# A change to a kernel

A Trainium2 kernel in Tile. Each change is traced through the code before it is run; then its result is given, and at the end why.

## The inputs

From the reference program:

~~~python
D_MODEL = 1024
BATCH = 1
SEQ = 1024
DEPTH = 1
CHUNK = 64
MIX_WIDTH = D_MODEL
POOL_WIDTH = D_MODEL // 2
POOL_GROUPS = 4
POOL_GROUP_DIM = POOL_WIDTH // POOL_GROUPS
POOL_WINDOWS = (2, 4, 8, 16)
GDN_WIDTH = MIX_WIDTH - POOL_WIDTH
GDN_HEADS = 4
GDN_HEAD_DIM = GDN_WIDTH // GDN_HEADS
CONV_WIDTH = 4
D_FF = 4 * D_MODEL
EPS = 1e-6
IN_WIDTH = POOL_WIDTH + 4 * GDN_WIDTH + 2 * GDN_HEADS
kernel_name = "hybrid_pool_gdn_trunk"
_drawn_inputs = setup_inputs
def setup_inputs(seed: int = 0) -> dict:
    key = jax.random.key(seed)
    ks = jax.random.split(key, 16)
    nrm = jax.random.normal
    H, Dh = GDN_HEADS, GDN_HEAD_DIM
    x = nrm(ks[0], (BATCH, SEQ, D_MODEL), jnp.float32)
    norm_mix = 1.0 + 0.02 * nrm(ks[1], (DEPTH, D_MODEL), jnp.float32)
    w_in = nrm(ks[2], (DEPTH, D_MODEL, IN_WIDTH), jnp.float32) * D_MODEL ** -0.5
    conv_w = nrm(ks[3], (DEPTH, CONV_WIDTH, 3 * GDN_WIDTH), jnp.float32) * CONV_WIDTH ** -0.5
    w_pool = nrm(ks[4], (DEPTH, POOL_GROUPS, POOL_GROUP_DIM, POOL_GROUP_DIM), jnp.float32) * POOL_GROUP_DIM ** -0.5
    pool_scale = 1.0 + 0.1 * nrm(ks[5], (DEPTH, POOL_WIDTH), jnp.float32)
    a_log = jnp.log(jax.random.uniform(ks[6], (DEPTH, H), jnp.float32, 1.0, 16.0))
    dt = jnp.exp(jax.random.uniform(ks[7], (DEPTH, H), jnp.float32, math.log(1e-3), math.log(1e-1)))
    dt_bias = dt + jnp.log(-jnp.expm1(-dt))
    gdn_norm = 1.0 + 0.02 * nrm(ks[8], (DEPTH, Dh), jnp.float32)
    w_out = nrm(ks[9], (DEPTH, MIX_WIDTH, D_MODEL), jnp.float32) * MIX_WIDTH ** -0.5
    norm_mlp = 1.0 + 0.02 * nrm(ks[10], (DEPTH, D_MODEL), jnp.float32)
    w_up = nrm(ks[11], (DEPTH, D_MODEL, D_FF), jnp.float32) * D_MODEL ** -0.5
    w_down = nrm(ks[12], (DEPTH, D_FF, D_MODEL), jnp.float32) * D_FF ** -0.5
    norm_final = 1.0 + 0.02 * nrm(ks[13], (D_MODEL,), jnp.float32)
    return {"x": x, "norm_mix": norm_mix, "w_in": w_in, "conv_w": conv_w, "w_pool": w_pool,
            "pool_scale": pool_scale, "a_log": a_log, "dt_bias": dt_bias, "gdn_norm": gdn_norm,
            "w_out": w_out, "norm_mlp": norm_mlp, "w_up": w_up, "w_down": w_down,
            "norm_final": norm_final}
def setup_inputs(seed=0):
    import zlib
    import numpy as np
    out = dict(_drawn_inputs(seed))
    spreads = {}
    factors = {'norm_mix': 3.284,
     'gdn_norm': 20.044,
     'norm_mlp': 11.431,
     'norm_final': 20.313,
     'pool_scale': 2.874}
    for name, (base, spread) in spreads.items():
        noise = np.random.default_rng([zlib.crc32(name.encode()), seed]).standard_normal(out[name].shape)
        drawn = base * np.exp(spread * noise) if base else spread * noise
        out[name] = __import__('jax').numpy.asarray(drawn.astype(out[name].dtype))
    for name, factor in factors.items():
        out[name] = (out[name] * factor).astype(out[name].dtype)
    return out
~~~

## The kernel

This version passes the check below. Parts that the changes do not touch are left out, as marked.

~~~python
from contextlib import ExitStack
import concourse.bass as bass
import concourse.tile as tile
from concourse import mybir
from concourse._compat import with_exitstack
F32 = mybir.dt.float32
F32R = mybir.dt.float32r
F16 = mybir.dt.float16
AF = mybir.ActivationFunctionType
ALU = mybir.AluOpType
PSUM = bass.MemoryType.PSUM
P = 128
D = 1024
S = 1024
FF = 4096
KT = D // P
NT = S // P
NH = 4
HALF = 512
CH = HALF // P
EPS = 1e-6
@with_exitstack
def hybrid_trunk(ctx, tc, x, norm_mix, w_in, conv_w, w_pool, pool_scale, a_log, dt_bias,
                 gdn_norm, w_out, norm_mlp, w_up, w_down, norm_final, out):
    nc = tc.nc
    V, A, G, T = nc.vector, nc.scalar, nc.gpsimd, nc.tensor
# ... lines 27 to 40 left out
    x2, out2 = x[0], out[0]
    w_in2, w_out2, w_up2, w_down2 = w_in[0], w_out[0], w_up[0], w_down[0]
    def opened(**kw):
        c = tc.tile_pool(**kw)
        return c, c.__enter__()
    def close(c):
        c.__exit__(None, None, None)
    const = ctx.enter_context(tc.tile_pool(name="const", bufs=1))
    ws = ctx.enter_context(tc.tile_pool(name="ws", bufs=2))
    big = ctx.enter_context(tc.tile_pool(name="big", bufs=9))
    psa = ctx.enter_context(tc.tile_pool(name="psa", bufs=2, space=PSUM))
    def acc_bank():
        return psa.tile([P, HALF], F32, name="acc", tag="acc")
    def big_tile(nm, shape, dt=F32):
        return big.tile([P] + shape, dt, name=nm, tag="big")
    xin = {}
    def load_x(i):
        xin[i] = []
        for j in range(2):
            t = big_tile("xin", [2, D])
            for e in range(2):
                r0 = (CH * i + 2 * j + e) * P
                nc.sync.dma_start(out=t[:, e, :], in_=x2[r0:r0 + P, :])
            xin[i].append(t)
    ident = const.tile([P, P], F32, name="ident")
    G.memset(ident, 1.0)
    G.affine_select(ident, ident, pattern=[[-1, P]], compare_op=ALU.is_equal, fill=0.0, base=0, channel_multiplier=1)
    mhalf = const.tile([P, 4], F32, name="mhalf")
    G.memset(mhalf, -0.5)
    gpc, gp = opened(name="gp", bufs=1, side="right")
    psgc, psg = opened(name="psg", bufs=6, space=PSUM)
    upc, upp = opened(name="up", bufs=1)
    cvc, cvp = opened(name="cv", bufs=2, side="right")
    def turned(nm, *srcs):
        n = sum(src.shape[0] for src in srcs)
        rows = cvp.tile([n, P], F32, name=f"r{nm}", tag="cy")
        r0 = 0
        for src in srcs:
            nc.sync.dma_start(out=rows[r0:r0 + src.shape[0]], in_=src)
            r0 += src.shape[0]
        return rows, const.tile([P, n], F32, name=nm)
    def turn_rows(rows, cols):
        n = cols.shape[-1]
        pc = work_bank()
        T.transpose(pc[:, :n], rows, ident[:n, :n])
        A.copy(cols, pc[:, :n])
    def work_bank():
        return psg.tile([P, HALF], F32, name="bank", tag="bank")
# ... lines 89 to 91 left out
    last = {}
    def split_w(src, shape, eng, hp=None, ht="wh", lt="wl", bufs=5, rp=None, rbufs=3):
        raw = (rp or ws).tile(shape, F32, name="raw", tag="raw", bufs=rbufs)
        last["load"] = nc.sync.dma_start(out=raw, in_=src)
        hp = hp or ws
        hi = hp.tile(shape, F32R, name=ht, tag=ht, bufs=bufs)
        lo = hp.tile(shape, F32R, name=lt, tag=lt, bufs=bufs)
        A.copy(hi, raw)
        eng.tensor_tensor(lo, raw, hi.bitcast(F32), op=ALU.subtract)
        return hi, lo
    def mm3(acc, wh, wl, mh, ml, first, last, goes_on=False):
        T.matmul(acc, wh, mh, first, False, goes_on)
        T.matmul(acc, wh, ml, False, False, goes_on)
        T.matmul(acc, wl, mh, False, last, goes_on)
    def mm3_steps(acc, wh, wl, mh, ml, first, last):
        T.matmul(acc, wh, mh, start=first, stop=False)
        yield
        T.matmul(acc, wh, ml, start=False, stop=False)
        yield
        T.matmul(acc, wl, mh, start=False, stop=last)
        yield
    def rsqrt(s):
        n = s.shape[-1]
        last["rsqrt"] = G.tensor_tensor(s, s, mhalf[:, :n], op=ALU.pow)
    def rms_rstd(src, junk, st):
        A.activation(junk, src, AF.Square, accum_out=st)
        V.tensor_scalar(st, st, 1.0 / D, EPS, op0=ALU.mult, op1=ALU.add)
        rsqrt(st)
    def rms_tokens(src, xn):
        st = ws.tile([P, 1], F32, name="st", tag="st", bufs=4)
        rms_rstd(src, xn, st)
        V.tensor_scalar(xn, src, st, None, op0=ALU.mult)
    def turn(xs, k, pt, js=range(4)):
        for j in js:
            T.transpose(pt[:, j * P:(j + 1) * P], xs[j][:, k * P:(k + 1) * P], ident)
    def weigh(pt, k, hi, lo, nw):
        A.activation(hi, pt, AF.Copy, scale=nw[:, k:k + 1])
        last["lo"] = V.scalar_tensor_tensor(lo, pt, nw[:, k:k + 1], hi, op0=ALU.mult, op1=ALU.subtract)
    def u_part(i, q):
        return [upp.tile([P, 4, HALF], F32R, name=f"u{m}{i}", tag=f"u{m}", bufs=2) for m in "hl"]
    def norm_u(i):
        xs = []
        for j in range(2):
            xn = big_tile("xn", [2, D])
            for e in range(2):
                rms_tokens(xin[i][j][:, e, :], xn[:, e, :])
                xs.append(xn[:, e, :])
# ... lines 139 to 141 left out
    banks = [acc_bank() if k < 2 else work_bank() for k in range(KT)]
    for j in range(4):
        for k in range(KT):
            turn(xs, k, banks[k], [j])
    for q in range(2):
        th, tl = u_part(0, q)
        for k in range(4):
            weigh(banks[4 * q + k], 4 * q + k, th[:, k, :], tl[:, k, :], nmix)
            u[0][0].append(th[:, k, :])
            u[0][1].append(tl[:, k, :])
    wv = w_in2.rearrange("(k p) c -> p k c", p=P)
    def in_weights(col, eng):
        return [split_w(wv[:, 2 * b:2 * b + 2, col:col + 256], [P, 2, 256], eng) for b in range(4)]
    first_weights = in_weights(512 + 512, G)
    ready = ExitStack()
    for what in ("load", "rsqrt", "lo"):
        ready.enter_context(tc.issue_after(last[what].ins))
    rows, cols = turned("cols", conv_w[0].rearrange("i (t p) -> (i t) p", p=P),
                        pool_scale[0].rearrange("(k p) -> k p", p=P), gdn_norm,
                        norm_mlp[0].rearrange("(k p) -> k p", p=P))
    pscale, gnorm, nmlp = cols[:, 48:52], const.tile([P, 1], F32, name="gnorm"), cols[:, 53:61]
    alog_b = const.tile([P, NH], F32, name="alog_b")
# ... lines 164 to 172 stand in the diff
    V.tensor_scalar(alog_b, alog_b, -1.0, None, op0=ALU.mult)
# ... lines 174 to 197 stand in the diff
        G.memset(m3[:, :, b:2 * b], -1.0)
        G.affine_select(m3, m3, pattern=[[-2 * b, nb], [0, 2 * b]], compare_op=ALU.is_ge, fill=0.0, base=0,
                        channel_multiplier=1)
# ... lines 201 to 213 stand in the diff
        flags[name] = T.now + after
    def start(g):
        strands.append([g, T.now])
    def advance():
        for st in strands:
            if isinstance(st[1], str):
                if st[1] not in flags:
                    continue
                st[1] = flags[st[1]]
            if st[1] <= T.now:
                try:
                    r = next(st[0])
                    st[1] = r if isinstance(r, str) else T.now + r
                except StopIteration:
                    strands.remove(st)
                return True
        return False
    def run(dense):
        for r in dense:
            until = T.now + (r if isinstance(r, float) else 0.0)
            while T.now < until or isinstance(r, str) and not flags.get(r, T.now + 1) <= T.now:
                if not advance():
                    T.now += 0.1
            while advance():
                pass
    def finish():
        while strands:
            if not advance():
                T.now += 0.1
# ... lines 243 to 249 stand in the diff
            T.matmul(pa[:16], wab[:, k, :], lo[k], start=False, stop=(k == KT - 1))
        abT = cvp.tile([16, HALF], F32, name="abT", tag="cy")
        A.copy(abT, pa[:16])
        yield 1.5
# ... lines 254 to 262 stand in the diff
        beta, kds, egl, eg, neg = (small(nm, keep=True) for nm in ("beta", "kds", "egl", "eg", "neg"))
        V.tensor_tensor(ga, ab[:, :, 0:4], dtb_b.unsqueeze(1).broadcast_to(sm), op=ALU.add)
        V.tensor_scalar(gs, ga, -1.0, None, op0=ALU.mult)
        V.tensor_tensor(gs, ga, gs, op=ALU.max)
        A.activation(ge, gs, AF.Exp, scale=-1.0)
        V.tensor_scalar(gu, ge, 1.0, None, op0=ALU.add)
        V.tensor_scalar(gs, gu, -1.0, None, op0=ALU.add)
        V.tensor_tensor(gs, ge, gs, op=ALU.subtract)
        V.reciprocal(gr, gu)
        V.tensor_tensor(gs, gs, gr, op=ALU.mult)
        A.activation(gu, gu, AF.Ln)
        V.tensor_tensor(gu, gu, gs, op=ALU.add)
        V.tensor_scalar(ga, ga, 0.0, None, op0=ALU.max)
        V.tensor_tensor(ga, ga, gu, op=ALU.add)
        V.tensor_tensor(ga, ga, alog_b.unsqueeze(1).broadcast_to(sm), op=ALU.mult)
        V.tensor_copy(g_hi, ga)
        V.tensor_tensor(g_lo, ga, g_hi, op=ALU.subtract)
        A.activation(ge, ab[:, :, 4:8], AF.Exp, scale=-1.0)
        V.tensor_scalar(ge, ge, 1.0, None, op0=ALU.add)
        V.reciprocal(beta, ge)
        yield 6.0
        pg = work_bank()
        n = CH * NH
        for o, w in ((0, u_r), (n, ones_r), (2 * n, upto_r)):
            for first, g in ((True, g_hi), (False, g_lo)):
                T.matmul(pg[:, o:o + n], w, g.rearrange("p c h -> p (c h)"), start=first, stop=not first)
        A.activation(kds, pg[:, 0:n].rearrange("p (c h) -> p c h", h=NH), AF.Exp)
        V.tensor_tensor(kds, kds, beta, op=ALU.mult)
        A.activation(egl, pg[:, n:2 * n].rearrange("p (c h) -> p c h", h=NH), AF.Exp)
        A.activation(eg, pg[:, 2 * n:3 * n].rearrange("p (c h) -> p c h", h=NH), AF.Exp)
        V.tensor_scalar(neg, eg, -1.0, None, op0=ALU.mult)
        res[i] = g_hi, g_lo, beta, kds, egl, eg, neg
        done(f"gates{i}", 1.5)
    def conv_silu(i, acc, t, dst):
        cr = cvp.tile([P, 3 + HALF], F32, name="cr", tag="cr")
        if i == 0:
            V.memset(cr[:, 0:3], 0.0)
        else:
            V.tensor_copy(cr[:, 0:3], chalo[:, t, :])
        A.copy(cr[:, 3:], acc)
        if i == 0:
            V.tensor_copy(chalo[:, t, :], cr[:, HALF:HALF + 3])
        cy = cvp.tile([P, HALF], F32, name="cy", tag="cy")
        tap = [cols[:, e * 12 + t:e * 12 + t + 1] for e in range(4)]
        A.activation(cy, acc, AF.Copy, scale=tap[3])
        for e in range(3):
            V.scalar_tensor_tensor(cy, cr[:, e:e + HALF], tap[e], cy, op0=ALU.mult, op1=ALU.add)
        A.activation(dst, cy, AF.Tanh, scale=0.5)
        V.scalar_tensor_tensor(dst, dst, 1.0, cy, op0=ALU.add, op1=ALU.mult)
    def pool_group(i, acc, g, dst):
        w = 2 << g
        W = 16 + HALF
        pr = cvp.tile([P, W], F32, name="pr", tag="cr")
        if i == 0:
            V.memset(pr[:, 0:16], 0.0)
        else:
            V.tensor_copy(pr[:, 0:16], phalo[:, g, :])
        A.copy(pr[:, 16:], acc)
        if i == 0:
            V.tensor_copy(phalo[:, g, :], pr[:, HALF:HALF + 16])
        cur, n = pr, 1
        while n < w:
            nxt = cvp.tile([P, W], F32, name="nxt", tag="cy")
            V.tensor_copy(nxt[:, 0:n], cur[:, 0:n])
            V.tensor_tensor(nxt[:, n:], cur[:, n:], cur[:, :W - n], op=ALU.add)
# ... lines 328 to 334 stand in the diff
            o = 32
        V.scalar_tensor_tensor(pr[:, o:], cur[:, o:], 1.0 / w, pr[:, o:], op0=ALU.mult, op1=ALU.subtract)
        wr = cvp.tile([P, P], F32, name="wr", tag="wr", bufs=1)
        nc.sync.dma_start(out=wr, in_=w_pool[0, g])
        wgh = cvp.tile([P, P], F32R, name="wgh", tag="wgh", bufs=1)
        wgl = cvp.tile([P, P], F32R, name="wgl", tag="wgl", bufs=1)
        V.tensor_copy(wgh, wr)
        V.tensor_tensor(wgl, wr, wgh, op=ALU.subtract)
        ph = cvp.tile([P, HALF], F32R, name="ph", tag="ph", bufs=1)
        pl = cvp.tile([P, HALF], F32R, name="pl", tag="pl", bufs=1)
        A.copy(ph, pr[:, 16:])
        V.tensor_tensor(pl, pr[:, 16:], ph, op=ALU.subtract)
        yield 8.0 + g
        pp = work_bank()
        mm3(pp, wgh, wgl, ph, pl, True, True)
        A.activation(dst, pp, AF.Copy, scale=pscale[:, g:g + 1])
        done(f"p{i}{g}", 1.5)
    qT, kT, vT, zT, pT = {}, {}, {}, {}, {}
    COL = {"q": (512, qT), "k": (1024, kT), "v": (1536, vT), "z": (2048, zT), "p": (0, pT)}
    def project(i, what, eng, between=None):
        c0, dst = COL[what]
        hi, lo = u[i]
        dst[i] = big_tile(f"{what}T", [NH, HALF])
        for j in range(2):
# ... lines 359 to 361 left out
            wt = first_weights if i == 0 and what == "k" and j == 0 else in_weights(col, eng)
            acc = [acc_bank(), acc_bank()]
            for q in range(2):
                if i == 1 and what == "k" and j == 0:
                    yield f"u1{q}"
                for t in range(2):
                    for k in range(4 * q, 4 * q + 4):
                        wh, wl = (m[:, k % 2, t * P:(t + 1) * P] for m in wt[k // 2])
                        yield from mm3_steps(acc[t], wh, wl, hi[k], lo[k], k == 0, k == KT - 1)
                    if q == 0:
                        continue
                    h = 2 * j + t
                    d = dst[i][:, h, :]
                    if what == "p":
                        start(pool_group(i, acc[t], h, d))
                    elif what == "z":
                        A.activation(d, acc[t], AF.Tanh, scale=0.5)
                        V.scalar_tensor_tensor(d, d, 1.0, acc[t], op0=ALU.add, op1=ALU.mult)
                    else:
                        conv_silu(i, acc[t], "qkv".index(what) * 4 + h, d)
                if i == 0 and what == "p" and j == 1:
                    done(f"u0{q}")
        done(f"{what}{i}", 6.0)
# ... lines 385 to 387 left out
    hs = [P, NH, P]
    def bc(m):
        return m.unsqueeze(1).broadcast_to(hs)
    def bcol(m):
        return m.unsqueeze(2).broadcast_to(hs)
    def flat(m):
        return m.rearrange("p h c -> p (h c)")
    def gt(nm, bufs=1, dt=F32, shape=hs, tag=None):
        return gp.tile(shape, dt, name=nm, tag=tag or nm, bufs=bufs)
    def bank():
        return work_bank().rearrange("p (h c) -> p h c", h=NH)
    def mm(acc, lhsT, rhs, start=True, stop=True):
        for h in range(NH):
            T.matmul(acc[:, h, :], lhsT[:, h, :], rhs[:, h, :], start=start, stop=stop)
    def tr(acc, src):
        for h in range(NH):
            T.transpose(acc[:, h, :], src[:, h, :], ident)
    def squares(src, acc):
        junk = gt("junk", dt=F16, shape=[P, P])
        for h in range(NH):
            A.activation(junk, src[:, h, :], AF.Square, accum_out=acc[:, h:h + 1])
    def of_half(m, c):
        return m[c // CH][:, :, (c % CH) * P:(c % CH + 1) * P]
    def prepare(c, r):
        g_hi, g_lo, beta, kds, egl, eg, neg = (m[:, c % CH, :] for m in gts[c // CH])
        rh, rl = gt("rh", dt=F32R), gt("rl", dt=F32R)
        for dst, gg in ((rh, g_hi), (rl, g_lo)):
            for h in range(NH):
                A.activation(dst[:, h, :], upto, AF.Copy, scale=gg[:, h:h + 1].bitcast(F32))
        yield 2.0 * SLACK
        pd, pk = bank(), bank()
        T.matmul(pd, u_r, flat(rh), start=True, stop=False)
        T.matmul(pd, u_r, flat(rl), start=False, stop=True)
# ... lines 421 to 423 left out
        G.tensor_tensor(dec, dec, bc(upto), op=ALU.mult)
        ds = gt("ds", tag="rh")
        G.tensor_tensor(ds, dec, bc(ident), op=ALU.subtract)
        rk = gt("rk", 2, shape=[P, NH])
        squares(pk, rk)
        V.tensor_scalar(rk, rk, 4 * EPS, None, op0=ALU.add)
        rsqrt(rk)
        kn = gt("kn")
        V.tensor_tensor(kn, pk, bcol(rk), op=ALU.mult)
        yield KHOP
        pn = bank()
        tr(pn, kn)
        knT = gt("knT", 2)
        A.copy(knT, pn)
        kd = gt("kd", 2)
        G.tensor_tensor(kd, kn, bcol(kds), op=ALU.mult)
        yield 1.2 * SLACK
        pm = bank()
        mm(pm, knT, knT)
        m = gt("m")
        for h in range(NH):
            V.scalar_tensor_tensor(m[:, h, :], pm[:, h, :], beta[:, h:h + 1], ds[:, h, :], op0=ALU.mult, op1=ALU.mult)
        m1, m2 = gt("m1", 2, F16), gt("m2", 2, F16)
        V.tensor_copy(m1, m)
        G.tensor_tensor(m2, m, m1, op=ALU.subtract)
        V.tensor_tensor(m1, m1, bc(ident_h), op=ALU.add)
        r.update(m1=m1, m2=m2, kd=kd, egl=egl, beta=beta, knT=knT, dec=dec, eg=eg, neg=neg)
        done(f"prepared{c}", 2.5 * SLACK)
    def query(c, r):
        qc = of_half(qT, c)
        sq = gt("sq")
        A.activation(sq, qc, AF.Square)
        yield 1.0 * SLACK
        pa, ps = bank(), work_bank()
        mm(pa, r["knT"], qc)
        for h in range(NH):
            T.matmul(ps[:, h:h + 1], sq[:, h, :], ones_c, start=True, stop=True)
        at = gt("at", 2)
# ... lines 462 to 468 left out
    def invert(c, r):
# ... lines 470 to 472 left out
        V.tensor_tensor(b0, m1, bc(lev[0]), op=ALU.mult)
        V.tensor_tensor(tt, b0, bc(ident_h), op=ALU.add)
        yield 1.0 * SLACK
        pt = bank()
# ... lines 477 to 480 left out
        for l in range(1, 7):
            bl = gt("bl", 2, F16)
# ... lines 483 to 488 left out
            pt, ptt = bank(), bank()
# ... lines 490 to 498 left out
    def correct(c, r):
# ... lines 500 to 505 left out
        V.tensor_tensor(ee, bc(ident), pe, op=ALU.subtract)
        yield 1.0 * SLACK
        p1 = bank()
        mm(p1, ee, tt)
        hh = gt("hh", dt=F16)
        V.tensor_tensor(hh, p1, tt, op=ALU.add)
# ... lines 512 to 519 left out
        V.tensor_tensor(ti, p2, tt, op=ALU.add)
        v = gt("v")
        A.activation(v, pv, AF.Copy, scale=0.5)
# ... lines 523 to 525 left out
    def scan(c, r):
# ... lines 527 to 536 left out
        py = bank()
# ... lines 538 to 566 left out
        on = po if old is not None else gt("on", tag="w")
        V.tensor_tensor(on, po, bcol(so), op=ALU.mult)
        done(f"scan{c}", 1.0)
        yield 4.0 * SLACK
        pt = bank()
        tr(pt, on)
        A.activation(of_half(qT, c), pt, AF.Copy, scale=gnorm)
# ... lines 574 to 604 left out
    def second_u(xs):
        for q in range(2):
            yield f"u0{q}"
            th, tl = u_part(1, q)
            for k in range(4):
                pt = work_bank()
# ... lines 611 to 617 left out
    ht, pools = [], {}
    def load_h(i):
        for j in range(2):
            t = big_tile("h", [2, D])
            for e in range(2):
                r0 = (CH * i + 2 * j + e) * P
                nc.sync.dma_start(out=t[:, e, :], in_=x2[r0:r0 + P, :])
            ht.extend([t[:, 0, :], t[:, 1, :]])
    def wout_weights(n, ks):
        return [split_w(wov[:, k, n * HALF:(n + 1) * HALF], [P, HALF], V,
                        *((pools["wo"], "woh", "wol", 4) if k >= 4 else ())) for k in ks]
    def gate_out(t):
        i, cs = t // CH, (t % CH) * P
        o = qT[i][:, :, cs:cs + P]
        G.tensor_tensor(o, o, zT[i][:, :, cs:cs + P], op=ALU.mult)
    def out_split(t):
        i, cs = t // CH, (t % CH) * P
        mh = pools["mo"].tile([P, KT, P], F32R, name="mh", tag="mh")
        ml = pools["mo"].tile([P, KT, P], F32R, name="ml", tag="ml")
        for o, src in ((0, pT), (4, qT)):
            A.copy(mh[:, o:o + 4, :], src[i][:, :, cs:cs + P])
            V.tensor_tensor(ml[:, o:o + 4, :], src[i][:, :, cs:cs + P], mh[:, o:o + 4, :], op=ALU.subtract)
        return mh, ml
    def out_proj(t, n, wt, bank, parts=None):
        mh, ml = parts or out_split(t)
        acc = bank()
        for k in range(KT):
            wh, wl = wt[k]
            yield from mm3_steps(acc, mh[:, k, :], ml[:, k, :], wh, wl, k == 0, k == KT - 1)
        hsl = ht[t][:, n * HALF:(n + 1) * HALF]
        V.tensor_tensor(hsl, acc, hsl, op=ALU.add)
    def gated(ts):
        for t in ts:
# ... lines 651 to 655 left out
    def late_cols():
        yield 4.0
        turn_rows(rows, cols)
        V.tensor_scalar(gnorm, cols[:, 52:53], 0.5, None, op0=ALU.mult)
    def conv_done():
        for g in range(NH):
            yield f"p1{g}"
        close(cvc)
        pools["moc"], pools["mo"] = opened(name="mo", bufs=2, side="right")
        start(gated(range(CH)))
    def dense():
        start(late_cols())
        yield from project(0, "k", G)
# ... lines 669 to 677 left out
        yield from project(1, "k", G)
        start(gates(1, *u[1], gts))
        yield from project(1, "q", G)
        yield from project(1, "v", G)
        yield from project(1, "p", G)
        yield from project(1, "z", G, conv_done)
        yield "g0"
        parts = out_split(0)
        wt[0] = wout_weights(0, range(4))
        close(upc)
        pools["woc"], pools["wo"] = opened(name="wo", bufs=2)
        wt[0] += wout_weights(0, range(4, KT))
        load_h(0)
        for n in range(2):
            if n:
                wt[1] = wout_weights(1, range(KT))
            for t in range(CH):
                if not n:
                    yield f"g{t}"
                yield from out_proj(t, n, wt[n], acc_bank, parts)
                parts = None
        load_h(1)
        start(gated(range(CH, NT - 1)))
        for t in range(CH, NT - 1):
            yield f"g{t}"
            yield from out_proj(t, 1, wt[1], acc_bank)
    def norm_v(i, j):
        xn = big_tile("xn2", [2, D])
        for e in range(2):
            rms_tokens(ht[CH * i + 2 * j + e], xn[:, e, :])
# ... lines 708 to 712 left out
    close(pools["moc"])
    close(gpc)
    pools["moc"], pools["mo"] = opened(name="mo2", bufs=2)
    parts = out_split(NT - 1)
    TH, TL = {}, {}
    u2c, u2p = opened(name="u2", bufs=1, side="right", reuse_waits="tile")
    ub = [P, 4, HALF]
    for i in (1, 2):
        TH[i], TL[i] = (u2p.tile(ub, F32R, name=f"t{m}{i}") for m in "hl")
    R = {21: u2p.tile(ub, F32, name="r21", tag="r21"), 11: big_tile("r11", [4, HALF])}
    w2c, w2p = opened(name="w2", bufs=4, side="right", reuse_waits="tile")
    def whole(g):
        for _ in g:
            pass
    def turn_first(xs):
        for k in range(KT):
            pt = acc_bank() if k < 2 else work_bank()
            turn(xs, k, pt)
            i, j = (1, k) if k < 4 else (2, k - 4)
            weigh(pt, k, TH[i][:, j, :], TL[i][:, j, :], nmlp)
            A.activation(R[11 if k < 4 else 21][:, j, :], pt, AF.Copy, scale=nmlp[:, k:k + 1])
    turn_first(xs)
    whole(out_proj(NT - 1, 1, wt[1], acc_bank, parts))
    wt[0] = [split_w(wov[:, k, :HALF], [P, HALF], V, *((w2p, "w2h", "w2l", 4, w2p, 6) if k >= 4 else (None, "wh", "wl", 5)))
             for k in range(KT)]
    whole(out_proj(4, 0, wt[0], work_bank))
    whole(out_proj(5, 0, wt[0], work_bank))
    ys = norm_v(1, 0)
    whole(out_proj(6, 0, wt[0], work_bank))
    whole(out_proj(7, 0, wt[0], work_bank))
    ys += norm_v(1, 1)
    close(pools["moc"])
# ... lines 745 to 760 stand in the diff
            j = k % 4
            A.activation(R[12 if k < 4 else 22][:, j, :], pt, AF.Copy, scale=nmlp[:, k:k + 1])
# ... lines 763 to 778 stand in the diff
        A.copy(hi, src)
        V.tensor_tensor(lo, src, hi.bitcast(F32), op=ALU.subtract)
        return hi, lo
    raws, tmp, made2 = {}, {}, set()
    def up_load(p):
        raws[p] = big_tile("wu", [KT, 256])
        nc.sync.dma_start(out=raws[p], in_=wuv[:, :, p * 256:(p + 1) * 256])
    def up_ready(p, i):
        r = raws[p]
        a11, a12, a21, a22 = r[:, :4, :P], r[:, 4:, :P], r[:, :4, P:], r[:, 4:, P:]
        if i == 1:
            G.tensor_tensor(a21, a21, a22, op=ALU.add)
        if i == 6:
            G.tensor_tensor(a11, a21, a11, op=ALU.subtract)
        src = {1: a11, 2: a12, 3: a12, 4: a22, 5: a21, 6: a11, 7: a11}[i]
        if i == 7:
            G.tensor_tensor(a11, a22, a11, op=ALU.subtract)
        out = split(src, [P, 4, P], ws, "wh", "wl", 5)
        made2.add((p, i))
# ... lines 798 to 807 stand in the diff
            m[{1: "a", 6: "b", 5: "c"}[i]] = work_bank()
        acc = m[{1: "a", 2: "a", 6: "b", 7: "b", 4: "b", 5: "c", 3: "c"}[i]]
        for j in range(4):
# ... lines 811 to 835 stand in the diff
        order += [(p, i) for i in (1, 6, 2, 7, 5, 4, 3)]
    LEAD = 2
    first = {}
    for n, e in enumerate(order):
        if e != "turn" and e[0] not in first:
            first[e[0]] = n
    ready = {}
    todo = [e for e in order if e != "turn"]
    loaded = done_n = 0
    def get_ready(upto):
        nonlocal done_n, loaded
        while done_n < min(upto, len(todo)):
            p, i = todo[done_n]
            while loaded <= min(p + 1, NPAIR - 1):
                up_load(loaded)
                loaded += 1
            ready[(p, i)] = up_ready(p, i)
            done_n += 1
    used = 0
    for e in order:
        if e == "turn":
            turn_second(ys)
            continue
        get_ready(used + 1 + LEAD)
        up_product(*e, ready.pop(e))
        used += 1
# ... lines 862 to 965 stand in the diff
_OUTS = [((1, 1024, 1024), 'float32')]
def kernel(**inputs):
    import numpy as _np
    import concourse.bacc as _bacc
    import concourse.tile as _tile
    from concourse import mybir as _mybir
    from concourse.bass_utils import run_bass_kernel_spmd as _run
    nc = _bacc.Bacc("TRN2", target_bir_lowering=False, num_devices=1)
    arrays, args = {}, []
    for name in _INS:
        a = _np.ascontiguousarray(inputs[name])
        arrays[f"in_{name}_dram"] = a
        args.append(nc.dram_tensor(f"in_{name}_dram", a.shape, _mybir.dt.from_np(a.dtype), kind="ExternalInput").ap())
    for i, (shape, dtype) in enumerate(_OUTS):
        dt = _mybir.dt.from_np(_np.dtype(dtype))
        args.append(nc.dram_tensor(f"out_{i}_dram", shape, dt, kind="ExternalOutput").ap())
    with _tile.TileContext(nc, schedule_with_timeline_sim=True) as tc:
# ... lines 983 to 986 left out
~~~

## The check

Each version is built for the chip and then run in the instruction-level simulator with its race detector on. The run must end, and the outputs must be finite and agree with the reference within bounds. A version can fail by a data race, a semaphore race, a deadlock, NaN or inf, wrong values, a read of memory that it has not written, or a refusal by the build. The simulator fills memory that was never written with NaN and refuses most reads of bytes that still belong to an earlier tile. Tile gives a tile its slot at its first write; tiles of one tag take their slots in the order in which the code first writes them, while other ready work may be reordered; a deadlock over slots is found when the kernel is built. The race detector takes semaphore waits and drains, with what follows from them, as order. Queue order serves between TensorE's matmuls and transposes, except in the row-tile case below; on another engine it does not order a compute instruction's write after an earlier compute instruction's read, whatever the distance. It also counts as data races, when nothing orders them, two engines on one PSUM bank and 32-partition quadrant, reads included; two matmuls from different row tiles of one tiling mode into one bank and quadrant; and two Pool instructions in which different Q7 cores both read or both write the same 16 partitions, the cores being counted from each operand's start partition. A wait on an engine's compute instruction covers its earlier compute instructions. Most reads of SBUF or PSUM bytes last written under another tensor's name are refused, padding included.

## Change 1, to the kernel above

~~~diff
--- before.py
+++ after.py
@@ -164,9 +164,9 @@
     dtb_b = const.tile([P, NH], F32, name="dtb_b")
     nc.sync.dma_start(out=alog_b, in_=a_log.broadcast_to([P, NH]))
     nc.sync.dma_start(out=dtb_b, in_=dt_bias.broadcast_to([P, NH]))
-    wab_r = const.tile([P, KT, 8], F32, name="wab_r")
+    wab_r = gp.tile([P, KT, 8], F32, name="wab_r")
     nc.sync.dma_start(out=wab_r, in_=w_in2[:, 2560:2568].rearrange("(k p) c -> p k c", p=P))
-    wab = const.tile([P, KT, 16], F32R, name="wab")
+    wab = gp.tile([P, KT, 16], F32R, name="wab")
     V.tensor_copy(wab[:, :, 0:8], wab_r)
     V.tensor_tensor(wab[:, :, 8:16], wab_r, wab[:, :, 0:8], op=ALU.subtract)
     A.activation(alog_b, alog_b, AF.Exp)
@@ -174,24 +174,24 @@
     low_t = cvp.tile([P, P], F32, name="low_t", tag="cy")
     G.memset(low_t, 1.0)
     G.affine_select(low_t, low_t, pattern=[[-1, P]], compare_op=ALU.is_gt, fill=0.0, base=0, channel_multiplier=1)
-    u_r = const.tile([P, P], F32R, name="u_r")
+    u_r = gp.tile([P, P], F32R, name="u_r")
     V.tensor_copy(u_r, low_t)
     ones_f = cvp.tile([P, P], F32, name="ones_f", tag="cy")
     G.memset(ones_f, 1.0)
-    ones_r = const.tile([P, P], F32R, name="ones_r")
+    ones_r = gp.tile([P, P], F32R, name="ones_r")
     V.tensor_copy(ones_r, ones_f)
-    ones_c = const.tile([P, 1], F32, name="ones_c")
+    ones_c = gp.tile([P, 1], F32, name="ones_c")
     G.memset(ones_c, 1.0)
-    ident_h = const.tile([P, P], F16, name="ident_h")
+    ident_h = gp.tile([P, P], F16, name="ident_h")
     V.tensor_copy(ident_h, ident)
-    upto = const.tile([P, P], F32, name="upto")
+    upto = gp.tile([P, P], F32, name="upto")
     V.tensor_tensor(upto, ones_f, low_t, op=ALU.subtract)
-    upto_r = const.tile([P, P], F32R, name="upto_r")
+    upto_r = gp.tile([P, P], F32R, name="upto_r")
     V.tensor_copy(upto_r, upto)
     lev = []
     for l in range(7):
         b = 1 << l
-        m = const.tile([P, P], F16, name=f"lev{l}")
+        m = gp.tile([P, P], F16, name=f"lev{l}")
         nb = P // (2 * b)
         m3 = m.rearrange("p (n q) -> p n q", q=2 * b)
         G.memset(m3[:, :, 0:b], 0.0)
@@ -201,13 +201,13 @@
         G.affine_select(m3, m3, pattern=[[2 * b, nb], [0, 2 * b]], compare_op=ALU.is_gt, fill=0.0, base=b,
                         channel_multiplier=-1)
         lev.append(m)
-    cnt_i = const.tile([P, 16], mybir.dt.int32, name="cnt_i")
+    cnt_i = gp.tile([P, 16], mybir.dt.int32, name="cnt_i")
     G.iota(cnt_i, pattern=[[1, 16]], base=1, channel_multiplier=0)
-    rcnt = const.tile([P, 16], F32, name="rcnt")
+    rcnt = gp.tile([P, 16], F32, name="rcnt")
     V.tensor_copy(rcnt, cnt_i)
     V.reciprocal(rcnt, rcnt)
-    chalo = const.tile([P, 12, 3], F32, name="chalo")
-    phalo = const.tile([P, NH, 16], F32, name="phalo")
+    chalo = gp.tile([P, 12, 3], F32, name="chalo")
+    phalo = gp.tile([P, NH, 16], F32, name="phalo")
     ready.close()
     flags, strands = {}, []
     def done(name, after=0.0):
@@ -243,7 +243,7 @@
     sm = [P, CH, NH]
     def gates(i, hi, lo, res):
         def small(nm, dt=F32, keep=False):
-            return const.tile(sm, dt, name=f"{nm}{i}" if keep else nm, tag=f"{nm}{i}" if keep else nm)
+            return gp.tile(sm, dt, name=f"{nm}{i}" if keep else nm, tag=f"{nm}{i}" if keep else nm)
         pa = work_bank()
         for k in range(KT):
             T.matmul(pa[:16], wab[:, k, :], hi[k], start=(k == 0), stop=False)
@@ -254,9 +254,9 @@
         pa = work_bank()
         for c in range(CH):
             T.transpose(pa[:, c * 16:(c + 1) * 16], abT[:, c * P:(c + 1) * P], ident[:16, :16])
-        ab2 = const.tile([P, CH, 16], F32, name="ab2", tag="ab2")
+        ab2 = gp.tile([P, CH, 16], F32, name="ab2", tag="ab2")
         A.copy(ab2, pa[:, :CH * 16].rearrange("p (c e) -> p c e", e=16))
-        ab = const.tile([P, CH, 8], F32, name="ab", tag="ab")
+        ab = gp.tile([P, CH, 8], F32, name="ab", tag="ab")
         V.tensor_tensor(ab, ab2[:, :, 0:8], ab2[:, :, 8:16], op=ALU.add)
         ga, gr, ge, gu, gs = small("ga"), small("gr"), small("ge"), small("gu"), small("gs")
         g_hi, g_lo = small("g_hi", F32R, True), small("g_lo", F32R, True)
@@ -328,7 +328,7 @@
             cur, n = nxt, 2 * n
         o = 16
         if i == 0:
-            hd = const.tile([P, 16], F32, name="hd", tag="gr")
+            hd = gp.tile([P, 16], F32, name="hd", tag="gr")
             V.tensor_scalar(hd, rcnt, 1.0 / w, None, op0=ALU.max)
             V.tensor_tensor(hd, hd, cur[:, 16:32], op=ALU.mult)
             V.tensor_tensor(pr[:, 16:32], hd, pr[:, 16:32], op=ALU.subtract)
@@ -745,16 +745,20 @@
     close(pools["woc"])
     close(w2c)
     u3c, u3p = opened(name="u3", bufs=1, side="right", reuse_waits="tile")
-    u3 = lambda nm, dt: u3p.tile(ub, dt, name=nm, tag="u3", bufs=7)
-    R[12], R[22], R[2] = (u3(f"r{n}", F32) for n in (12, 22, 2))
-    cpc, cp = opened(name="cp", bufs=2, reuse_waits="tile")
+    u3 = lambda nm, dt: u3p.tile(ub, dt, name=nm, tag="u3", bufs=6)
+    R[12], R[22] = (u3(f"r{n}", F32) for n in (12, 22))
+    cpc, cp = opened(name="cp", bufs=9, reuse_waits="tile")
     hdp = ctx.enter_context(tc.tile_pool(name="hd", bufs=1, space=bass.MemoryType.DRAM))
-    NPAIR, BQ = FF // 256, 4
-    NB = NPAIR // BQ
-    hd = [hdp.tile([P, 4, BQ, HALF], F32, name=f"hd{b}") for b in range(NB)]
-    H11, H12, H21, H22 = range(4)
+    NPAIR = FF // 256
+    NS = NPAIR // 2
+    hd = [{i: hdp.tile([P, 2, HALF], F32, name=f"hd{s}_{i}") for i in range(1, 8)} for s in range(NS)]
     wuv = w_up2.rearrange("(k p) f -> p k f", p=P)
+    def c_tile(nm):
+        return cp.tile([P, HALF], F32, name=nm, tag="c")
     def turn_second(ys):
+        R[2] = [c_tile("r2") for _ in range(4)]
+        def block(r, j):
+            return R[2][j] if r == 2 else R[r][:, j, :]
         for k in range(KT):
             pt = acc_bank() if k < 2 else work_bank()
             turn(ys, k, pt)
@@ -763,16 +767,16 @@
             if k < 4:
                 V.tensor_tensor(R[11][:, j, :], R[12][:, j, :], R[11][:, j, :], op=ALU.subtract)
             else:
-                V.tensor_tensor(R[2][:, j, :], R[22][:, j, :], R[11][:, j, :], op=ALU.subtract)
+                V.tensor_tensor(R[2][j], R[22][:, j, :], R[11][:, j, :], op=ALU.subtract)
                 G.tensor_tensor(R[12][:, j, :], R[22][:, j, :], R[12][:, j, :], op=ALU.subtract)
-                G.tensor_tensor(R[21][:, j, :], R[21][:, j, :], R[2][:, j, :], op=ALU.subtract)
+                G.tensor_tensor(R[21][:, j, :], R[21][:, j, :], R[2][j], op=ALU.subtract)
         for i, r in ((6, 2), (7, 12), (5, 11), (4, 21), (3, 22)):
             TH[i] = (big_tile(f"th{i}", [4, HALF], F32R) if i in (5, 4) else
                      u2p.tile(ub, F32R, name="th3", tag="r21") if i == 3 else u3(f"th{i}", F32R))
             TL[i] = big_tile("tl3", [4, HALF], F32R) if i == 3 else u3(f"tl{i}", F32R)
             for j in range(4):
-                A.copy(TH[i][:, j, :], R[r][:, j, :])
-                V.tensor_tensor(TL[i][:, j, :], R[r][:, j, :], TH[i][:, j, :].bitcast(F32), op=ALU.subtract)
+                A.copy(TH[i][:, j, :], block(r, j))
+                V.tensor_tensor(TL[i][:, j, :], block(r, j), TH[i][:, j, :].bitcast(F32), op=ALU.subtract)
     def split(src, shape, hp, ht, lt, bufs):
         hi = hp.tile(shape, F32R, name=ht, tag=ht, bufs=bufs)
         lo = hp.tile(shape, F32R, name=lt, tag=lt, bufs=bufs)
@@ -798,10 +802,23 @@
         if i in (2, 6) and {(p, 2), (p, 6)} <= made2:
             G.tensor_tensor(a12, a12, a11, op=ALU.subtract)
         return out
-    def hidden(p, c, src, dst):
+    def keep(p, i, t):
+        nc.sync.dma_start(out=hd[p // 2][i][:, p % 2, :], in_=t)
+    def hidden(src, dst):
         A.activation(dst, src, AF.Relu)
         A.activation(dst, dst, AF.Square)
-        nc.sync.dma_start(out=hd[p // BQ][:, c, p % BQ, :], in_=dst)
+    def combine(p):
+        m = tmp.pop(p)
+        h11, h21, h22, h12 = m["h11"], m["p1"], m["u3"], m["u2"]
+        s1, s2, s4 = c_tile("s1"), c_tile("s2"), c_tile("s4")
+        V.tensor_tensor(s1, h12, h22, op=ALU.add)
+        keep(p, 5, s1)
+        V.tensor_tensor(s2, s1, h11, op=ALU.subtract)
+        keep(p, 6, s2)
+        V.tensor_tensor(h12, h11, h12, op=ALU.subtract)
+        keep(p, 7, h12)
+        V.tensor_tensor(s4, h21, s2, op=ALU.subtract)
+        keep(p, 3, s4)
     def up_product(p, i, w):
         m = tmp.setdefault(p, {})
         if i in (1, 6, 5):
@@ -811,25 +828,30 @@
             mm3(acc, w[0][:, j, :], w[1][:, j, :], TH[i][:, j, :], TL[i][:, j, :], i in (1, 6, 5) and j == 0, j == 3,
                 i not in (1, 6, 5))
         if i == 1:
-            m["p1"] = cp.tile([P, HALF], F32, name="p1", tag="c")
+            m["p1"] = c_tile("p1")
             A.copy(m["p1"], acc)
         elif i == 2:
-            hidden(p, H11, acc, cp.tile([P, HALF], F32, name="h11", tag="c"))
+            m["h11"] = c_tile("h11")
+            hidden(acc, m["h11"])
+            keep(p, 1, m["h11"])
         elif i == 6:
             m["u2"] = ws.tile([P, HALF], F32, name="u2", tag="raw", bufs=3)
             V.tensor_tensor(m["u2"], acc, m["p1"], op=ALU.add)
         elif i == 7:
-            m["u3"] = ws.tile([P, HALF], F32, name="u3", tag="raw", bufs=3)
+            m["u3"] = c_tile("u3") if p == 1 else ws.tile([P, HALF], F32, name="u3", tag="raw", bufs=3)
             V.tensor_tensor(m["u3"], acc, m["p1"], op=ALU.add)
         elif i == 5:
             V.tensor_tensor(m["u3"], acc, m["u3"], op=ALU.add)
-            hidden(p, H22, m["u3"], m["u3"])
+            hidden(m["u3"], m["u3"])
+            keep(p, 4, m["u3"])
         elif i == 4:
             V.tensor_tensor(m["p1"], acc, m["p1"], op=ALU.add)
-            hidden(p, H21, m["p1"], m["p1"])
+            hidden(m["p1"], m["p1"])
+            keep(p, 2, m["p1"])
         else:
             V.tensor_tensor(m["u2"], acc, m["u2"], op=ALU.add)
-            hidden(p, H12, m["u2"], m["u2"])
+            hidden(m["u2"], m["u2"])
+            combine(p)
     order = [(0, 1), (1, 1), (0, 2), (1, 2), "turn"]
     order += [(0, 6), (1, 6), (0, 7), (1, 7), (0, 5), (1, 5), (0, 4), (1, 4), (0, 3), (1, 3)]
     for p in range(2, NPAIR):
@@ -862,104 +884,103 @@
     close(cpc)
     close(u3c)
     close(u2c)
-    abc, abp = opened(name="ab", bufs=8, side="right", reuse_waits="tile")
-    spc, sp = opened(name="sp", bufs=2, side="right", reuse_waits="tile")
-    nfc, nf = opened(name="nf", bufs=1, reuse_waits="tile")
+    wrc, wr = opened(name="wr", bufs=4, side="right", reuse_waits="tile")
+    xrc, xr = opened(name="xr", bufs=4, side="right", reuse_waits="tile")
+    nfc, nf = opened(name="nf", bufs=1, side="right", reuse_waits="tile")
+    spc, sp = opened(name="sp", bufs=3, side="right", reuse_waits="tile")
+    w2c, w2 = opened(name="wr2", bufs=4, reuse_waits="tile")
+    pair2 = [P, 2, HALF]
     nfin = nf.tile([P, D], F32, name="nfin")
-    nc.sync.dma_start(out=nfin, in_=norm_final.rearrange("(o n) -> o n", o=1).broadcast_to([P, D]))
-    n_ab = 0
-    def block_tile(nm):
-        nonlocal n_ab
-        n_ab += 1
-        if (n_ab - 1) % 13 < 5:
-            return big_tile(nm, [BQ, HALF])
-        return abp.tile(ub, F32, name=nm, tag="ab")
-    blocks = {}
-    def block_load(b, which):
-        bl = blocks.setdefault(b, {})
-        wdv = w_down2[b * BQ * 256:(b + 1) * BQ * 256].rearrange("(q e p) n -> e p q n", q=BQ, e=2)
-        for nm in which:
-            t = bl[nm] = block_tile(nm)
-            if nm[0] == "a":
-                src = hd[b][:, {"a11": H11, "a12": H21, "a21": H12, "a22": H22}[nm]]
-            else:
-                e, n = int(nm[1]) - 1, int(nm[2]) - 1
-                src = wdv[e][:, :, n * HALF:(n + 1) * HALF]
-            nc.sync.dma_start(out=t, in_=src)
-    def sums(b, s, what):
-        r = {k: v[:, 2 * s:2 * s + 2, :] for k, v in blocks[b].items()}
-        for o, x, y, op in what:
-            G.tensor_tensor(r[o], r[x], r[y], op=getattr(ALU, op))
-    SUMS = {2: [("a21", "a21", "a22", "add"), ("b12", "b12", "b11", "subtract")],
-            5: [("a11", "a21", "a11", "subtract"), ("b12", "b22", "b12", "subtract")],
-            6: [("a12", "a12", "a11", "subtract")],
-            3: [("a11", "a22", "a11", "subtract"), ("b11", "b12", "b11", "subtract")],
-            7: [("b21", "b21", "b12", "subtract")]}
-    OPS = {1: ("a11", "b11"), 2: ("a12", "b21"), 3: ("a12", "b22"), 4: ("a22", "b21"), 5: ("a21", "b12"),
-           6: ("a11", "b12"), 7: ("a11", "b11")}
-    def down_ready(b, i, s):
-        r = blocks[b]
-        ops = [r[nm][:, 2 * s:2 * s + 2, :] for nm in OPS[i]]
-        if b == 0 and i == 1:
-            parts = [[split(o[:, q, :], [P, HALF], ws, "wh", "wl", 5) for o in ops] for q in range(2)]
-            out = [(*parts[q][0], *parts[q][1]) for q in range(2)]
-        else:
-            (sh, sl), (th, tl) = (split(o, [P, 2, HALF], sp, f"{m}h", f"{m}l", 2) for o, m in zip(ops, "st"))
-            out = [(sh[:, q, :], sl[:, q, :], th[:, q, :], tl[:, q, :]) for q in range(2)]
-        sums(b, s, SUMS.get(i, ()))
-        return out
+    wdv = w_down2.rearrange("(s q e p) n -> s e p q n", s=NS, q=2, e=2)
+    LOADS = {1: (11,), 2: (21,), 6: (22,), 5: (12, 11), 7: (22, 12), 3: (22,), 4: (21,)}
+    kept, raw_x, raw_w = [], {}, {}
+    def down_load(i, s):
+        w = raw_w[(i, s)] = []
+        for n, blk in enumerate(LOADS[i]):
+            t = (wr if n == 0 else w2).tile(pair2, F32, name="w", tag="w")
+            e, c = blk // 10 - 1, blk % 10 - 1
+            nc.sync.dma_start(out=t, in_=wdv[s][e][:, :, c * HALF:(c + 1) * HALF])
+            w.append(t)
+        x = raw_x[(i, s)] = xr.tile(pair2, F32, name="x", tag="x")
+        nc.sync.dma_start(out=x, in_=hd[s][i])
+    def down_ready(i, s):
+        x, w = raw_x.pop((i, s)), raw_w.pop((i, s))
+        t = w[0]
+        if i == 5:
+            if s % 2 == 0:
+                kept.append(big_tile("kept", [4, HALF]))
+            t = kept[s // 2][:, 2 * (s % 2):2 * (s % 2) + 2, :]
+            V.tensor_tensor(t, w[0], w[1], op=ALU.subtract)
+        elif i == 6:
+            t = kept[s // 2][:, 2 * (s % 2):2 * (s % 2) + 2, :]
+            V.tensor_tensor(t, w[0], t, op=ALU.subtract)
+        elif i == 7:
+            V.tensor_tensor(t, w[0], w[1], op=ALU.subtract)
+        elif i == 4:
+            V.tensor_tensor(t, kept[s // 2][:, 2 * (s % 2):2 * (s % 2) + 2, :], w[0], op=ALU.subtract)
+        if (i, s) == (1, 0):
+            parts = [[split(o[:, q, :], [P, HALF], ws, "wh", "wl", 5) for o in (x, t)] for q in range(2)]
+            return [(*parts[q][0], *parts[q][1]) for q in range(2)]
+        (sh, sl), (th, tl) = (split(o, pair2, sp, f"{m}h", f"{m}l", 3) for o, m in ((x, "s"), (t, "t")))
+        return [(sh[:, q, :], sl[:, q, :], th[:, q, :], tl[:, q, :]) for q in range(2)]
     TARGET = {1: (0, 0), 6: (0, 1), 7: (1, 1), 4: (1, 0), 2: (0, 0), 5: (1, 1), 3: (0, 1)}
     chains = {}
-    def down_product(b, i, s, ops):
-        if s == 0 and i in (1, 2, 5):
-            for t in range(4):
-                bank = acc_bank() if i != 1 and t < 2 else work_bank()
-                chains[("a" if i == 1 else "b", t)] = bank
-        for t in range(4):
-            acc = chains[("a" if i in (1, 6, 7, 4) else "b", t)]
-            ts = slice(t * P, (t + 1) * P)
-            for q in range(2):
-                sh, sl, th, tl = ops[q]
-                mm3(acc, sh[:, ts], sl[:, ts], th, tl, i in (1, 2, 5) and s == 0 and q == 0, s == 1 and q == 1,
-                    i not in (1, 2, 5))
-            if s == 1:
-                m, n = TARGET[i]
-                hsl = ht[CH * m + t][:, n * HALF:(n + 1) * HALF]
-                V.tensor_tensor(hsl, acc, hsl, op=ALU.add)
-                if b == NB - 1 and i in (3, 7, 4):
-                    final(CH * m + t, [0, 1] if i == 3 else [1] if i == 7 else [0], i != 7)
-    outs = {}
+    def down_sums(i, t, sets, first, last):
+        acc = chains[("a" if i in (1, 6, 7, 4) else "b", t)]
+        ts = slice(t * P, (t + 1) * P)
+        units = [u for ops in sets for u in ops]
+        for n, (sh, sl, th, tl) in enumerate(units):
+            mm3(acc, sh[:, ts], sl[:, ts], th, tl, first and i in (1, 2, 5) and n == 0, last and n == len(units) - 1,
+                not (first and i in (1, 2, 5)))
+        if last:
+            m, n = TARGET[i]
+            hsl = ht[CH * m + t][:, n * HALF:(n + 1) * HALF]
+            V.tensor_tensor(hsl, acc, hsl, op=ALU.add)
+            if i in (3, 7, 4):
+                final(CH * m + t, [0, 1] if i == 3 else [1] if i == 7 else [0], i != 7)
+    stats = {}
     def final(t, ns, last):
-        if t not in outs:
-            o = abp.tile([P, 2, D], F32, name="o", tag="ab") if t % 2 == 0 else outs[t - 1][0]
-            st = nf.tile([P, 2], F32, name="stf", tag="stf", bufs=8)
-            outs[t] = o, st
-        o, st = outs[t][0][:, t % 2, :], outs[t][1]
+        if t not in stats:
+            stats[t] = nf.tile([P, 2], F32, name="stf", tag="stf", bufs=8)
+        st = stats[t]
         for n in ns:
             sl = slice(n * HALF, (n + 1) * HALF)
-            A.activation(o[:, sl], ht[t][:, sl], AF.Square, scale=1.0 / 32, accum_out=st[:, n:n + 1])
-            (V if n and t < CH else G if t < CH or n else V).tensor_tensor(o[:, sl], ht[t][:, sl], nfin[:, sl], op=ALU.mult)
+            junk = nf.tile([P, HALF], F32, name="junk", tag="junk", bufs=2)
+            A.activation(junk, ht[t][:, sl], AF.Square, scale=1.0 / 32, accum_out=st[:, n:n + 1])
+            V.tensor_tensor(ht[t][:, sl], ht[t][:, sl], nfin[:, sl], op=ALU.mult)
         if last:
             V.scalar_tensor_tensor(st[:, 0:1], st[:, 0:1], EPS, st[:, 1:2], op0=ALU.add, op1=ALU.add)
             rsqrt(st[:, 0:1])
-            V.tensor_scalar(o[:, :HALF], o[:, :HALF], st[:, 0:1], None, op0=ALU.mult)
-            nc.sync.dma_start(out=out2[t * P:(t + 1) * P, :HALF], in_=o[:, :HALF])
-            A.activation(o[:, HALF:], o[:, HALF:], AF.Copy, scale=st[:, 0:1])
-            nc.sync.dma_start(out=out2[t * P:(t + 1) * P, HALF:], in_=o[:, HALF:])
-    FIRST, REST = ("a11", "b11", "a12", "b21", "a21"), ("a22", "b12", "b22")
-    block_load(0, FIRST + REST)
-    todo = [(b, i, s) for b in range(NB) for i in (1, 2, 5, 6, 3, 7, 4) for s in range(2)]
-    ready = [down_ready(*todo[0])]
-    for n, e in enumerate(todo):
-        if n + 1 < len(todo):
-            b, i, s = todo[n + 1]
-            if i == 6 and s == 0 and b < NB - 1:
-                block_load(b + 1, FIRST + REST)
-            ready.append(down_ready(b, i, s))
-        down_product(*e, ready.pop(0))
+            V.tensor_scalar(ht[t][:, :HALF], ht[t][:, :HALF], st[:, 0:1], None, op0=ALU.mult)
+            nc.sync.dma_start(out=out2[t * P:(t + 1) * P, :HALF], in_=ht[t][:, :HALF])
+            A.activation(ht[t][:, HALF:], ht[t][:, HALF:], AF.Copy, scale=st[:, 0:1])
+            nc.sync.dma_start(out=out2[t * P:(t + 1) * P, HALF:], in_=ht[t][:, HALF:])
+    todo = [(i, s) for i in (1, 2, 5, 6, 7, 3, 4) for s in range(NS)]
+    ready, n_loaded, n_made = {}, 0, 0
+    for n, (i, s) in enumerate(todo):
+        while n_loaded < min(n + 4, len(todo)):
+            down_load(*todo[n_loaded])
+            n_loaded += 1
+        if n == 8:
+            nc.sync.dma_start(out=nfin, in_=norm_final.rearrange("(o n) -> o n", o=1).broadcast_to([P, D]))
+        while n_made < min(n + 3, len(todo)):
+            ready[todo[n_made]] = down_ready(*todo[n_made])
+            n_made += 1
+        if s == 0 and i in (1, 2, 5):
+            for t in range(4):
+                chains[("a" if i == 1 else "b", t)] = acc_bank() if i != 1 and t < 2 else work_bank()
+        if (i, s) == (4, NS - 2):
+            continue
+        sets = [ready.pop((i, s))]
+        if (i, s) == (4, NS - 1):
+            sets.insert(0, ready.pop((i, s - 1)))
+        for t in range(4):
+            down_sums(i, t, sets, s == 0, s == NS - 1)
+    close(w2c)
+    close(spc)
     close(nfc)
-    close(spc)
-    close(abc)
+    close(xrc)
+    close(wrc)
     close(psgc)
 _INS = ['x', 'norm_mix', 'w_in', 'conv_w', 'w_pool', 'pool_scale', 'a_log', 'dt_bias', 'gdn_norm',
         'w_out', 'norm_mlp', 'w_up', 'w_down', 'norm_final']
~~~

### Trace

1. The diff, hunk by hunk.
 - Setup: `wab_r`, `wab`, `u_r`, `ones_*`, `ident_h`, `upto*`, `lev`, `cnt_i`, `rcnt`, `chalo`, `phalo` and the gate tiles move from `const` to `gp`.
 - `pool_group`: `hd` moves to `gp`, tag `gr`.
 - Up stage: tag `u3` goes from 7 to 6 slots. `R[2]` becomes four `c` tiles. `cp` goes from 2 to 9 slots. DRAM `hd` becomes 8 dictionaries of 7 tiles.
 - `turn_second` reads `R[2]` through `block`.
 - `hidden` loses its DMA; `keep` and `combine` store seven Winograd operands.
 - `up_product`: `h11` and the `u3` of p=1 come from `cp`.
 - Down stage is rewritten: pools `wr`, `xr`, `nf`, `sp`, `wr2`; weights are summed on load; `final` works in place on `ht`.

2. Lifetime of the moved tiles. `gp` closes at `close(gpc)`, after the gating and the scan. Beyond the setup, the printed readers of `wab`, `u_r`, `ones_c`, `upto`, `lev`, `ident_h`, `chalo` and `rcnt` are `gates`, `prepare`, `query`, `invert`, `conv_silu` and `pool_group`, which all belong to the mixing part. `gnorm` and `cols` stay in `const`. `hd` `[P,16]` and `gr` `[P,4,4]` are both 64 bytes, so tag `gr` keeps its size. This closes.

3. Space in the up stage. A `ub` tile is 4·512·4 = 8192 bytes a partition, so `u3` falls by 8192. `cp` grows by 7·2048 = 14336. The rise is 6144. What leaves `const`: wab_r 256, wab 512, u_r 512, ones_r 512, ones_c 32, ident_h 256, upto 512, upto_r 512, lev 1792, cnt_i and rcnt 128, chalo 160, phalo 256, ab2 256, ab 128, five small tiles 320, fourteen kept gate tiles 896. That is 7040, more than 6144, so the up stage needs no more than before. In the down stage the old pools took about 64+32+4 KiB and the new ones take 16+16+8+48+16 = 104 KiB, a rise of 4 KiB under the same saving.

4. Slots of tag `c` (9). First writes in order: p1(0), p1(1), h11(0), h11(1), four r2 tiles, u3(1): nine. The tenth is `s1` of `combine(0)`, which can take an `r2` slot once the splits that read it are done. The r2 readers are the `R[21]` subtraction and the splits for i=6. Nothing here waits on itself.

5. Slots of tag `u3` (6). Writers in code order:
 - `R[12]`, `R[22]` in the k loop: slots 0, 1.
 - i=6: `TH[6]`, `TL[6]`: slots 2, 3.
 - i=7: `TH[7]`, `TL[7]`: slots 4, 5.
 - i=5: `TH[5]` is a `big` tile; `TL[5]` is the seventh `u3` tile.
 - i=4: `TH[4]` is a `big` tile; `TL[4]` is the eighth.
 - i=3: `TH[3]` is `u2p.tile(ub, F32R, name="th3", tag="r21")`; `TL[3]` is a `big` tile.
 
 So eight tiles share six slots, and two must be released before `TL[4]`. `R[12]` is last read by the i=7 split, so `TL[5]` gets slot 0. Which slot can `TL[4]` get?

6. Candidates for `TL[4]`. `R[22]` is read by `(3, 22)`, after i=4 in code order. Could that reader run early and free it? It writes `TH[3]` with `A.copy(TH[i][:, j, :], block(r, j))`, and `TH[3]` needs the one slot of tag `r21` in `u2p` (`bufs=1`), held by `R[21]`. `R[21]` is released only after its last reader, which is the i=4 split: `V.tensor_tensor(TL[i][:, j, :], block(r, j), ...)` with r=21, the very instruction that writes `TL[4]`. The circle is: `TL[4]` needs the slot of `R[22]`; `R[22]` needs `TH[3]` written; `TH[3]` needs the slot of `R[21]`; `R[21]` needs `TL[4]` written.

7. Could another `u3` tile leave first? `TH[6]`, `TL[6]`, `TH[7]`, `TL[7]` are read by products 6 and 7 of every pair, through p=15, and `TL[5]` by product 5 of every pair. Chain `b` of a pair is one bank for 6, 7 and 4, opened at 6 and finished at 4. Product (0,4) needs `TL[4]`, so each pair's `b` bank stays held. With 6 work banks, sixteen `b` banks cannot open before any product 4. None of those tiles can be released first.

8. Check against the count of the old code: seven slots for `R[12]`, `R[22]`, `R[2]`, `TH[6]`, `TL[6]`, `TH[7]`, `TL[7]`; then `TL[5]` and `TL[4]` took those of `R[2]` and `R[12]`, both free before i=4. `R[22]` kept its slot through i=3. Taking `R[2]` out removed one tile and one slot together, but `R[2]` was a tile that freed its slot, so the release now needed is that of `R[22]`. The count does not agree with six.

9. The stored operands. With a11=h11, a12=h21, a21=h12, a22=h22, `combine` keeps S1 = a21+a22, S2 = S1−a11, S3 = a11−a21, S4 = a12−S2. These match the removed `SUMS` values. Each store precedes its in-place reuse: `keep(p, 1, ...)` and `keep(p, 2, ...)` are DMAs from tiles not rewritten, and `h12` is rewritten to S3 only after S1 read it. The operands close.

10. The down weights. i=5: T1 = b12−b11. i=6: `kept` = b22−T1 = T2. i=7: b22−b12. i=4: `V.tensor_tensor(t, kept..., w[0], op=ALU.subtract)` gives T2−b21. The removed sum was `("b21", "b21", "b12", "subtract")`, that is b21−T2. Chain `a` adds products 1, 6, 7, 4 and then `V.tensor_tensor(hsl, acc, hsl, op=ALU.add)`. The lower left block is a21·b11+a22·b21 = P1+P6+P7−a22(T2−b21). Nothing negates h22 or the chain, so this block has the wrong sign on P4. The values would be finite and far off.

11. Down-stage order: product 7 targets (1,1) after product 5 did, and `final` takes halves [1] then [0]. Product 3 finishes (0,1) after 6. Chain `b` is reopened at 5 after 2 ended. These close, and PSUM reads of a partial sum are allowed when synchronised, as the Trainium skill states in its PSUM page.

12. Weighing. Two faults stand: the sign in product 4 of the down stage, which needs a run to show, and the slot circle of `u3` and `r21`, which depends on no schedule and is met when slots are given at build. The circle comes first. The forecast is a deadlock over slots in `turn_second`.

Verdict before the run: it deadlocks (chance of passing: 3 in 100).

### Result

The version deadlocked.

~~~text
DeadlockException: Deadlock detected!
Tile th3_6052 (needed by I-6054, InstTensorCopy from kernel.py::778) is waiting for a slot of tag 'r21' of pool 'u2' (bufs=1); all of that tag's slots are held by r21_5484.
Tile tl4_6043 (needed by I-6045, InstTensorTensor from kernel.py::779) is waiting for a slot of tag 'u3' of pool 'u3' (bufs=6); all of that tag's slots are held by r22_5784, th6_6012, th7_6022, tl5_6033, tl6_6013, tl7_6023.
Tile wh_6254 (needed by I-6256, InstTensorCopy from kernel.py::783) is waiting for a slot of tag 'wh' (without tag= or offset=, a tile's tag is its name) of pool 'ws' (bufs=5); all of that tag's slots are held by wh_6138, wh_6159, wh_6180, wh_6200, wh_6223.
If the tiles on a line above must be live at the same time, raise bufs= for their tag or give some of them another tag.
  line 1003, in kernel: with _tile.TileContext(nc, schedule_with_timeline_sim=True) as tc:
~~~

## Trying a fix

Step 6 found this circle: `tl4_6043` lacks one of the six `u3` slots, `r22_5784` keeps its own for `th3_6052`, and `th3_6052` waits for `r21_5484`. `R[22]` needs a refuge before `TL[4]`. Step 10's reversed subtraction in product 4 is mended too.

~~~diff
--- before.py
+++ after.py
@@ -759,5 +759,5 @@
         R[2] = [c_tile("r2") for _ in range(4)]
         def block(r, j):
-            return R[2][j] if r == 2 else R[r][:, j, :]
+            return R[r][j] if r in (2, 22) else R[r][:, j, :]
         for k in range(KT):
             pt = acc_bank() if k < 2 else work_bank()
@@ -772,4 +772,8 @@
                 G.tensor_tensor(R[21][:, j, :], R[21][:, j, :], R[2][j], op=ALU.subtract)
         for i, r in ((6, 2), (7, 12), (5, 11), (4, 21), (3, 22)):
+            if i == 4:
+                r22, R[22] = R[22], [c_tile("r22") for _ in range(4)]
+                for j in range(4):
+                    V.tensor_copy(R[22][j], r22[:, j, :])
             TH[i] = (big_tile(f"th{i}", [4, HALF], F32R) if i in (5, 4) else
                      u2p.tile(ub, F32R, name="th3", tag="r21") if i == 3 else u3(f"th{i}", F32R))
@@ -918,5 +922,5 @@
             V.tensor_tensor(t, w[0], w[1], op=ALU.subtract)
         elif i == 4:
-            V.tensor_tensor(t, kept[s // 2][:, 2 * (s % 2):2 * (s % 2) + 2, :], w[0], op=ALU.subtract)
+            V.tensor_tensor(t, w[0], kept[s // 2][:, 2 * (s % 2):2 * (s % 2) + 2, :], op=ALU.subtract)
         if (i, s) == (1, 0):
             parts = [[split(o[:, q, :], [P, HALF], ws, "wh", "wl", 5) for o in (x, t)] for q in range(2)]
~~~

The copies free `R[22]`'s slot before `TL[4]`; then `R[21]` leaves and `TH[3]` follows, with no space added. Tag `c` is tight: two `p1`, two `h11`, four `r22` and `u3` of p=1 make exactly nine, since `TL[3]` may wait for the first `wu` tile to leave. `s1` comes after product (0, 3), which needs the copies read anyway. Product 4 now uses b21−T2. The rewritten down stage, never run so far, is the main remaining risk. Chance of passing: 77 in 100.

The patched version stopped with an error in the simulator.

~~~text
RuntimeError: Attempt to read from psum tensor bank_8487 but that data is in the middle of an accumulation group. 
~~~

### A second try, on top of the first

The first fault is gone: slots are given and the run starts, so another fault it hid now shows. The message names only `bank_8487`, read inside an open accumulation group. It is likely the first bank read out in the down stage, by product 1. `down_sums` opens product 1's group at s=0 with `goes_on` False, but passes `not (first and i in (1, 2, 5))`, which is True for s=1 to 7. The stop at s=7 therefore goes out in the mode meant for adding to a closed group, likely without closing the group, and `V.tensor_tensor(hsl, acc, hsl, ...)` reads it. The removed `down_product` passed `i not in (1, 2, 5)`, False through its stop. The change brought this in; products 2 and 5 share the line. The repair restores that argument, so products 1, 2 and 5 close their groups, while 6, 7, 4 and 3 still add to closed ones.

~~~diff
--- before.py
+++ after.py
@@ -936,5 +936,5 @@
         for n, (sh, sl, th, tl) in enumerate(units):
             mm3(acc, sh[:, ts], sl[:, ts], th, tl, first and i in (1, 2, 5) and n == 0, last and n == len(units) - 1,
-                not (first and i in (1, 2, 5)))
+                i not in (1, 2, 5))
         if last:
             m, n = TARGET[i]
~~~

Products 1, 2 and 5 now keep one mode from their start at s=0 to their stop at s=7, so each read meets a closed group. The later products keep the mode that the up stage also uses. No slot or byte is added. The risks left are races or values in the rewritten down stage; its seven operand pairs and targets recount correctly with b21−T2 in product 4. Chance of passing: 88 in 100.

The patched version passed the check.

The last edit alone parts this run from the one before, so the refusal lay in the `goes_on` argument; the two edits of the first try were not tested apart, and the patched version was not run on a chip. The first try removes the circle. The last edit changes only `goes_on`; the operands, starts and stops are as before, so as far as the printed lines show it only quiets the check and mends nothing that a chip would meet. The change keeps its six `u3` slots, at the price of four `V.tensor_copy` and of `u3` of p=1 waiting in tag `c` for the last `r2` to leave. The printed lines show no other place to mend.

## Why change 1 failed

Tiles of a tag take slots in the order of their first writes, and a slot is free only after the last use, read or write, of the tile in it. The first half comes from the check. Before the change the slot of `R[2]` served here: its last reader is the i=6 split, which waits for neither `TL[4]` nor `TH[3]`. The change took that early release away with the slot.

The repair gives `R[22]` an early last reader instead, a copy into `c` tiles that needs only the ninth `c` slot and the room left by `R[2]`.

The first try's run showed a second fault. The simulator follows an accumulation group opened with `goes_on` False until the group counts as closed, and refuses a read of its PSUM data in between. The two runs show that the group counts as closed when `goes_on` stays False up to its stop, and not when it turns True after the first step. What the argument sets is not printed; that it is meant for products added after a stop is inferred from its use in `up_product` and the removed `down_product`. Before the change `down_product` fixed it by the product alone. The Trainium skill's page on PSUM says that the stop flag has no observable effect on the chip and that a synchronised read of a partial sum is allowed.

On a chip. The build stops while the instructions are being ordered, so no program exists and nothing reaches a chip.

The trace in hindsight. Steps 5 to 7 decided it. Step 4 holds as well: `s1` is written only in `combine(0)`, after product 3, which the circle blocks, so tag `c` adds no second circle. Step 9 rests on removed `SUMS` lines that are printed. Step 10's sign fault was mended before any run could show it, so the pass does not prove it alone; the removed `SUMS` line for product 7 does bear it out. The fault in `goes_on` stood behind the slot circle, in the argument of `mm3` inside `down_sums`, and took the first try's run to show. Step 11 missed it: its "These close" is false for the check, since it judged the reads by the chip's rule and did not follow `goes_on` past s=0. Step 12 therefore counts two faults where the check had three to refuse.

To carry over. When a tile leaves a tag together with one slot, list the tag's tiles in order of first write and name the reader that frees each reused slot; check that this reader's own output does not wait on a slot freed only by the waiting tile. When a loop over an accumulation group is rewritten, compare each flag of its matmuls at the first, a middle and the last step.
